# A change to a kernel

A Trainium2 kernel in Tile. Each change is traced through the code before it is run; then its result is given, and at the end why.

## The inputs

From the reference program:

~~~python
D_MODEL = 1024
BATCH = 1
SEQ = 1024
DEPTH = 1
HEAD_DIM = 64
A_Q_HEADS = 8
A_KV_HEADS = 2
A_GROUP = A_Q_HEADS // A_KV_HEADS
A_WINDOW = 128
B_HEADS = 8
B_BRANCHES = ((128, 1), (512, 4), (2048, 16))
ROT_DIM = HEAD_DIM // 4
ROPE_THETA = 500000.0
D_FF = 4 * D_MODEL
A_Q_W = A_Q_HEADS * HEAD_DIM
A_KV_W = A_KV_HEADS * HEAD_DIM
B_W = B_HEADS * HEAD_DIM
MIX_W = A_Q_W + B_W
IN_W = A_Q_W + 2 * A_KV_W + 3 * B_W
N_MOD = 6
BLOCK = 128
EPS = 1e-6
NEG_INF = -1e30
kernel_name = 'hybrid_swa_sink_dilated_sqrelu_block'
_drawn_inputs = setup_inputs
def setup_inputs(seed: int = 0) -> dict:
    key = jax.random.key(seed)
    ks = jax.random.split(key, 17)
    f32 = jnp.float32
    def gain(k, n):
        return 1.0 + 0.05 * jax.random.normal(k, (DEPTH, n), f32)
    x = jax.random.normal(ks[0], (BATCH, SEQ, D_MODEL), f32)
    c = jax.random.normal(ks[1], (BATCH, D_MODEL), f32)
    offsets = jax.random.randint(ks[2], (BATCH, 1), 0, 1024, dtype=jnp.int32)
    positions = offsets + jnp.arange(SEQ, dtype=jnp.int32)[None, :]
    w_ada = jax.random.normal(ks[3], (DEPTH, D_MODEL, N_MOD * D_MODEL), f32) * D_MODEL ** -0.5
    b_ada = 0.02 * jax.random.normal(ks[4], (DEPTH, N_MOD * D_MODEL), f32)
    g_attn_pre = gain(ks[5], D_MODEL)
    g_attn_post = gain(ks[6], D_MODEL)
    w_in = jax.random.normal(ks[7], (DEPTH, D_MODEL, IN_W), f32) * D_MODEL ** -0.5
    sink_a = jax.random.normal(ks[8], (DEPTH, A_Q_HEADS), f32)
    g_mix_a = gain(ks[9], A_Q_W)
    g_mix_b = gain(ks[10], B_W)
    w_out = jax.random.normal(ks[11], (DEPTH, MIX_W, D_MODEL), f32) * MIX_W ** -0.5
    g_mlp_pre = gain(ks[12], D_MODEL)
    g_mlp_post = gain(ks[13], D_MODEL)
    w_up = jax.random.normal(ks[14], (DEPTH, D_MODEL, D_FF), f32) * D_MODEL ** -0.5
    w_down = jax.random.normal(ks[15], (DEPTH, D_FF, D_MODEL), f32) * D_FF ** -0.5
    return {'x': x, 'c': c, 'positions': positions, 'w_ada': w_ada, 'b_ada': b_ada,
            'g_attn_pre': g_attn_pre, 'g_attn_post': g_attn_post, 'w_in': w_in,
            'sink_a': sink_a, 'g_mix_a': g_mix_a, 'g_mix_b': g_mix_b, 'w_out': w_out,
            'g_mlp_pre': g_mlp_pre, 'g_mlp_post': g_mlp_post, 'w_up': w_up, 'w_down': w_down}
def setup_inputs(seed=0):
    import zlib
    import numpy as np
    out = dict(_drawn_inputs(seed))
    spreads = {}
    factors = {'sink_a': 8.0, 'g_mix_a': 2.867, 'g_mix_b': 3.076}
    for name, (base, spread) in spreads.items():
        noise = np.random.default_rng([zlib.crc32(name.encode()), seed]).standard_normal(out[name].shape)
        drawn = base * np.exp(spread * noise) if base else spread * noise
        out[name] = __import__('jax').numpy.asarray(drawn.astype(out[name].dtype))
    for name, factor in factors.items():
        out[name] = (out[name] * factor).astype(out[name].dtype)
    return out
~~~

## The kernel

This version passes the check below. Parts that the changes do not touch are left out, as marked.

~~~python
from contextlib import ExitStack
from functools import partial
import numpy as np
import concourse.bass as bass
import concourse.tile as tile
from concourse import mybir
from concourse._compat import with_exitstack
F32 = mybir.dt.float32
F32R = mybir.dt.float32r
I32 = mybir.dt.int32
BF16 = mybir.dt.bfloat16
AF = mybir.ActivationFunctionType
# ... lines 13 to 15 left out
P = 128
D = 1024
S = 1024
KC = D // P
TB = S // P
# ... lines 21 to 26 left out
def _split_const(value, top, bits, count):
    parts, rest, unit = [], value, 2.0 ** (top - bits)
    for _ in range(count):
        q = np.floor(rest / unit) * unit
        parts.append(float(q))
        rest -= q
        unit /= 2.0 ** bits
    return parts
# ... lines 35 to 53 left out
PARTS_B = (((0, 64, 2, "q", 0, 2), (1, 64, 2, "k", 0, 2)), ((0, 64, 2, "q", 1, 2), (1, 64, 2, "k", 1, 2)), ())
PARTS_A = (((0, 64, 2, "q", 0, 4), (1, 64, 2, "k", 0, 1)), ((0, 128, 1, "q", 1, 2),), ((0, 64, 1, "q", 2, 4),))
FIRST_B = [*range(0, 8), *range(16, 24), *range(8, 16), *range(24, 32)]
ROWS_B = [FIRST_B[r // 2] if r % 2 == 0 else 32 + r // 2 for r in range(64)]
ROWS_A = [r // 4 if r % 4 == 0 else 16 + 3 * (r // 4) + r % 4 - 1 for r in range(64)]
def _columns():
    out = []
    for u in range(6):
        if u > 1:
            q = [512 + 128 * u + 64 * h for h in range(2)]
            k, v = [x + 512 for x in q], [x + 1024 for x in q]
            parts, rows = PARTS_B, ROWS_B
        else:
            g = u
            q, k, v = [256 * g + 64 * h for h in range(4)], [512 + 64 * g], [640 + 64 * g]
            parts, rows = PARTS_A, ROWS_A
        for c in range(3):
            got = [h + d for h in v for d in range(64)] if c == 2 else []
            got = [0] * (P - len(got)) + got
            for p, n, step, whose, row, ds in parts[c]:
# ... lines 74 to 77 left out
def _host(inputs):
# ... lines 79 to 92 left out
    h["positions"] = np.ascontiguousarray(inputs["positions"][0].reshape(TB, P).T)
# ... lines 94 to 137 left out
class Sched:
# ... lines 139 to 149 left out
        o.dur, o.emit, o.deps, o.takes, o.gives = dur, emit, deps, takes, gives
        o.prio, o.after, o.kind, o.ev, o.gone = prio, after, kind, Ev(), False
# ... lines 152 to 154 left out
    def op(self, eng, dur, emit, deps=(), **kw):
        o = self.step(dur, emit, deps, **kw)
        o.alts = None
        if isinstance(eng, str):
            self.queue[eng].append(o)
        else:
            o.alts = dict(zip(eng, zip(dur, emit)))
            for e in eng:
                self.queue[e].append(o)
        return o.ev
# ... lines 165 to 186 left out
    def give_out(self, e, o, start):
# ... lines 188 to 192 left out
        end = start + dur
        if e == "SP":
            self.clk[e] = start + 0.62 * o.n
            self.dma = max(self.dma, start + 1.1) + max(dur, 0.62 * (o.n - 1))
            end = self.dma + 0.8
        else:
            self.clk[e] = end
        o.ev.t = end
        o.ev.eng = e
        o.gone = True
        for r, n in o.gives:
            r.give(end, n, e)
        self.end = end
# ... lines 206 to 281 left out
def t_dv(n):
    return 0.066 + 0.00104 * n
# ... lines 284 to 290 left out
AP_DV = 0.066
@with_exitstack
def hybrid_block(ctx: ExitStack, tc: tile.TileContext, x, positions, w_mod, w_ada, b_ada, g_attn_post, w_in, w_out,
# ... lines 294 to 296 left out
    V, A, G, T = nc.vector, nc.scalar, nc.gpsimd, nc.tensor
# ... lines 298 to 320 left out
    r_u, r_raw, r_h2, r_wo, r_s1, r_pre = Res(0), Res(0), Res(0), Res(0), Res(0), Res(2)
# ... lines 322 to 340 left out
    cosw = const.tile([P, TB, 8], F32, name="cosw")
    sinw = const.tile([P, TB, 2, 8], F32, name="sinw")
    nsink = const.tile([P, 8], F32, name="nsink")
    ssq = const.tile([P, TB], F32, name="ssq")
    rstd = const.tile([P, TB], F32, name="rstd")
# ... lines 346 to 351 left out
    x2_dram = [dram.tile([P, D], F32, name=f"x2_dram{i}") for i in range(TB)]
# ... lines 353 to 375 left out
    def load(emit, nbytes, deps=(), takes=(), prio=5, gives=(), after=None, n=1):
        return op("SP", nbytes / (345e3 if prio > -500 else 370e3), emit, deps, takes=takes, prio=prio, gives=gives, after=after, n=n)
# ... lines 378 to 387 left out
    posi = p0.tile([P, TB], I32, name="posi")
    posf = p0.tile([P, TB], F32, name="posf")
# ... lines 390 to 392 left out
    order0 += [("x", t) for t in range(4, TB)]
    for k in range(1, KC):
        order0 += [(k, 1), (k, 0)] + {1: [("w", 1)], 2: [("w", 2)], 3: [("w", 3)], 4: [("w", 4)], 5: [("w", 5)]}.get(k, [])
    beside = {a for n, a in enumerate(a for a in order0 if a[0] not in ("w", "x")) if n % 3 == 0}
# ... lines 397 to 404 left out
    def in_turn(emit, nbytes, ring):
        before, mine = gone[0], Ev()
# ... lines 407 to 409 left out
        return load(emit, nbytes, [before], takes=[(ring, 1)] if ring else [], prio=pri(), after=issued)
    e_c = load(lambda: nc.sync.dma_start(head[:], consts[:, 0:HEAD]), 106496, prio=pri())
# ... lines 412 to 420 left out
    def load_x(tb):
        def emit():
            x_t[tb] = p0.tile([P, 1024], F32, name="x_sb", tag="x_sb", bufs=TB)
# ... lines 424 to 426 left out
    def load_w(u, i, prio=None, deps=()):
# ... lines 428 to 432 left out
        else:
            w_rawe[u, i] = load(emit, 262144, deps, takes=[(r_wst, 1)], prio=prio)
    def split_w(*a):
# ... lines 436 to 438 left out
        def lo(eng):
# ... lines 440 to 444 left out
        if a[0] == 0:
            w_e[a] = op("DVE", t_dv(512), lo(V), [e], gives=[(r_wst, 1)], prio=0)
        else:
            w_e[a] = op(("DVE", "POOL"), (t_dv(512), t_ptt(512)), (lo(V), lo(G)),
                        [e] + ([e_hl[KC - 1, 1]] if a[0] == 1 else []), gives=[(r_wst, 1)], prio=3)
    e_posi = load(lambda: nc.sync.dma_start(posi[:], positions), 4096, prio=-999.5)
# ... lines 451 to 492 left out
    e_pos = op("DVE", 0.1, lambda: V.tensor_copy(posf[:], posi[:]), [e_posi], prio=1)
    ang = p0.tile([P, TB, 8], F32, name="ang")
    kq = p0.tile([P, TB, 8], F32, name="kq")
    turn_steps = [(0.22, lambda: V.tensor_tensor(ang[:], posf[:].unsqueeze(2).to_broadcast([P, TB, 8]),
                                                 inv_f.unsqueeze(1).to_broadcast([P, TB, 8]), ALU.mult))]
    def turns(inv, parts):
        turn_steps.append((0.2, lambda: V.tensor_scalar(kq[:], ang[:], inv, ROUND, ALU.mult, ALU.add)))
        turn_steps.append((0.2, lambda: V.tensor_scalar(kq[:], kq[:], -ROUND, None, ALU.add)))
        for part in parts:
# ... lines 502 to 555 left out
    def mod_chunk(k, half):
        b = {}
        ks, ts = slice(k * P, (k + 1) * P), slice(4 * half, 4 * half + 4)
# ... lines 559 to 573 left out
        e = op("DVE", t_dv(512), lambda: V.tensor_tensor(hl, b["h"][:], hh.bitcast(F32), ALU.subtract), [eh, e],
               gives=[(r_h, 1)], prio=0)
        e_hh[k, half], e_hl[k, half] = eh, e
    for tb in range(TB):
# ... lines 578 to 586 left out
    e_rope = op("DVE", 0.15, lambda: V.tensor_scalar(sinw[:, :, 0], sinw[:, :, 1], -1.0, None, ALU.mult),
                [e, e_hl[2, 1]], prio=0)
    def tables(groups, place, r_place, r_bank, bank, deps):
        for i in range(2):
            b = {}
            def f_rows(i=i, b=b):
                t = b["t"] = place()[:].rearrange("p (b r) -> p b r", b=TB)
# ... lines 594 to 615 left out
    def evac(u, x, c, get_ps, done, r_bank):
        isb = u > 1
        parts = (PARTS_B if isb else PARTS_A)[c]
        cs = slice(512 * x, 512 * x + 512)
# ... lines 620 to 629 left out
        if c == 0:
# ... lines 631 to 638 left out
            e0 = e_rot[u, x] = op("DVE", 4 * t_dv(512) + 0.3, f_rope, [done] + e_tab[x], takes=[(r_stg, 1)],
# ... lines 640 to 644 left out
        elif parts:
            n = P if c < 2 else parts[-1][1]
# ... lines 647 to 653 left out
            eh = op("ACT", t_ps(512) + AP_COST, f_hi, [done, e_rot[u, x]], takes=[(r_stg, 1)], prio=2)
            el = op("DVE", t_dv(512) + AP_DV, f_lo, [eh], gives=[(r_bank, 1)] if c < 2 else [], prio=2)
        if parts:
            for whose in ("k", "q") if c == 0 else ("q", "k"):
                mine = [a for a in parts if a[3] == whose]
# ... lines 659 to 662 left out
                for s_ in ((0, 1) if not both else (None,)):
# ... lines 664 to 685 left out
                    e = load(f_st, by, [eh if s_ == 0 else el] + ([] if new else [e_new[u, x]]),
# ... lines 687 to 696 left out
        e = op("ACT", t_ps(512), f_vt, [done] + ([el] if parts else []), takes=[(r_vt, 1)], gives=[(r_bank, 1)], prio=2)
# ... lines 698 to 716 left out
        e = load(f_vd, 524288, [e], prio=-11)
# ... lines 718 to 721 left out
        e_vf[u] = load(f_vf, 524288, [e], takes=[(r_vf, 1)], prio=-11)
# ... lines 723 to 728 left out
    def proj_mm(ps, u, c, k, x, part):
        i, n = w_at(u, c, k)
        t, w = slice(k * P, (k + 1) * P), w_hl[u, i]
        n = slice(n * P, n * P + P)
# ... lines 733 to 751 left out
    def first_unit():
# ... lines 753 to 755 left out
        last = {w_at(0, c, k)[0]: i for i, (k, _, _, c) in enumerate(order)}
        accs[FILL] = acc_at[FILL][0].tile([P, 512], F32, name="acc", tag=acc_at[FILL][1])
        acc_at[FILL][2].free.pop()
        for i, (k, part, x, c) in enumerate(order):
# ... lines 760 to 812 left out
    def open_attention():
# ... lines 814 to 830 left out
        e_mask = load(lambda: nc.sync.dma_start(masks[:], consts[:, CW_MB:CW]), 724992, prio=-20)
# ... lines 832 to 845 left out
    def ada_piece(i, eng, accp, psum, r_ps, r_acc=None):
# ... lines 847 to 852 left out
        el = load(f_load, 524288, takes=[(r_stg, 1)], prio=20)
# ... lines 854 to 873 left out
        n0 = (g % 2) * 512
# ... lines 875 to 883 left out
        if row:
            gate, gp = (gate_d[0], g_attn_post) if g < 2 else (gate_d[1], g_mlp_post)
            def f_gl():
                ada.gate[g] = t = stage("gate_st")
                nc.sync.dma_start(t[:, 0:512], b_ada[0:1, col:col + 512].to_broadcast([P, 512]))
                nc.sync.dma_start(t[:, 512:1024], gp[0:1, n0:n0 + 512].to_broadcast([P, 512]))
            eg = load(f_gl, 524288, [e], takes=[(r_stg, 1)], prio=19)
# ... lines 891 to 893 left out
            e1 = op("DVE", t_dv(512), f_g1, [ef, eg], gives=[(r_ps, 1)], prio=4)
# ... lines 895 to 900 left out
            e2 = op("DVE", t_dv(512), f_g2, [e1], prio=4)
            e_mod[g] = load(lambda: nc.sync.dma_start(gate[:, n0:n0 + 512], ada.gate[g][:, 0:512]), 262144, [e2],
                            gives=[(r_stg, 1)], prio=18)
        else:
            k0 = n0 // P
# ... lines 906 to 917 left out
    items = [(u, qb) for u in range(2) for qb in range(TB)]
# ... lines 919 to 977 left out
    def s_far(i, it, rec):
# ... lines 979 to 991 left out
        for g, parts in enumerate(PARTS):
            dur = sum(2 * t_mm(n) for _, _, _, n in parts)
            def f_s(g=g, parts=parts):
# ... lines 995 to 1000 left out
                for w, j, c0, n in parts:
# ... lines 1002 to 1018 left out
            for w, j, _, n in parts:
# ... lines 1020 to 1026 left out
                em = op("DVE", t_dv(n) + 0.05, f_max, [e, e_mask],
                        gives=[(r_s, 1)] if (w, j) == parts[-1][:2] else [], prio=1)
# ... lines 1029 to 1065 left out
        for w in range(2):
            for j in range(4):
# ... lines 1068 to 1071 left out
                rec.e_p[w].append(op(("POOL", "DVE"), (t_pts(n) + 0.05, t_d2(n) + AP_DV + 0.2), (part(G), part(V)), [e], prio=1))
    def s_a_(i, it, rec):
# ... lines 1074 to 1086 left out
        for j in range(2):
# ... lines 1088 to 1098 left out
            e = pe_op("s", 0.47, f_s, deps, takes=[(r_s, 1)],
                      gives=([(r_q, 1)] if qb % 4 == 3 else []) + ([(r_k, 1)] if qb == TB - 1 else []) if j else [],
# ... lines 1101 to 1124 left out
    def t_pv(i, it, rec, ch, nch):
# ... lines 1126 to 1179 left out
        gives = [(r_ph, 1)]
        if last:
            nv = 0 if isb else int(it[1] in (4, TB - 1))
# ... lines 1183 to 1188 left out
        if isb:
# ... lines 1190 to 1198 left out
            e_o[i] = load(lambda: nc.sync.dma_start(o_dram[tp][2 + u, 64 * h:64 * h + 64], ob["ot"][:]), 65536, [e],
                          gives=[(r_ot, 1)], prio=-5)
        else:
# ... lines 1202 to 1216 left out
            e_o[i] = load(f_st, 131072, [e], gives=[(r_ot, 1)], prio=-5, n=2)
    def t_far(i, it, rec, ch, nch):
# ... lines 1219 to 1224 left out
        blocks = [(j0 + d, x) for _, j0, xs in runs for d, x in enumerate(xs)]
        N = len(blocks)
        def f_t():
            p = b["pt"] = pt.tile([P, 512], F32, name="pt_ps", tag="t")
            for n, (j, x) in enumerate(blocks):
# ... lines 1230 to 1245 left out
        def f_pv():
# ... lines 1247 to 1249 left out
            for m, (key, j0, xs) in enumerate(runs):
# ... lines 1251 to 1267 left out
        gives = [(r_ph, 1)]
# ... lines 1269 to 1288 left out
        def stored():
            e_far.t, e_far.eng = sc.end + 1.5, "SP"
        e_o[i] = load(f_st, 131072, [e], gives=[(r_ot, 1)], prio=-5, n=2, after=stored)
# ... lines 1292 to 1301 left out
    def load_wo():
# ... lines 1303 to 1306 left out
        for k in range(KC):
# ... lines 1308 to 1310 left out
            e = load(f_l, 524288, takes=[(r_stg, 1), (r_pre, 1)], prio=-8)
# ... lines 1312 to 1321 left out
            ph2.e_wo[k] = op(("DVE", "POOL"), (t_dv(D) + AP_DV, t_pts(D) + t_ptt(D)), (f_lo, f_lo2), [eh],
                             gives=[(r_stg, 1), (r_pre, 1)], prio=4, crit=-1)
        return True
    def begin_out():
# ... lines 1326 to 1332 left out
        ph2.e_gate = load(f_gate, 524288, [e_mod[0], e_mod[1], ph2.e_left], takes=[(r_stg, 1)], prio=-2.5)
        ph2.tb, ph2.parts = 0, []
# ... lines 1335 to 1360 left out
    def feed_out():
        tb = ph2.tb
        if tb < 2:
            if not ph2.parts:
                ph2.parts = [out_block(0), out_block(1)]
                for p_ in ph2.parts:
                    next(p_)
            if st.att >= 36:
                for p_ in ph2.parts:
                    list(p_)
                ph2.tb = 2
        elif tb < TB and st.att >= (36, 38, 40, 40)[tb // 2] and len(sc.pe.get("dense", [])) <= 10:
            list(out_block(tb))
            ph2.tb += 1
        return ph2.tb == TB
    pairs = []
    def free_pair(i):
        pairs.append(i)
        r_hl.give(sc.end)
# ... lines 1380 to 1382 left out
    def last_chain(b, ey, ex):
        hs = (slice(0, 512), slice(512, 1024))
# ... lines 1385 to 1391 left out
        def norm(col, e0, e1):
            def c(i):
                return b["st"][:, col + i:col + i + 1]
            e0 = op("DVE", 0.1, lambda: V.tensor_scalar(c(0), c(0), 1.0 / D, EPS, ALU.mult, ALU.add), [e0], **kw)
            e1 = op("DVE", 0.2, lambda: V.scalar_tensor_tensor(c(2), c(1), 1.0 / D, c(0), ALU.mult, ALU.add), [e0, e1],
                    **kw)
            eh = op("DVE", 0.1, lambda: V.tensor_scalar(c(1), c(2), -0.5, None, ALU.mult), [e1], **kw)
            e1 = op("ACT", 0.22, lambda: A.activation(c(2), c(2), AF.Sqrt), [e1, eh], **kw)
# ... lines 1400 to 1403 left out
            return op("DVE", 0.65, f1, [e1], **kw)
# ... lines 1405 to 1416 left out
        for i in range(2):
# ... lines 1418 to 1420 left out
            ew.append(op("DVE", t_dv(512) + AP_DV, f_x, [er, eg[i], ex, s0, s1], gives=[(r_stg, 1)] if i else [], **kw))
            es.append(sq(i, 4, [ew[i]] + es))
        e_x2[TB - 1] = load(lambda: nc.sync.dma_start(x2_dram[TB - 1][:], b["y"][:]), 524288, ew, prio=-2)
        er = norm(4, *es)
        return [op("ACT", t_as(512) + AP_COST, lambda: A.mul(b["xn"][:, hs[0]], b["y"][:, hs[0]], b["st"][:, 6:7]), [er],
                   **kw),
                op("DVE", t_d2(512) + AP_DV, lambda: V.tensor_scalar(b["xn"][:, hs[1]], b["y"][:, hs[1]], b["st"][:, 6:7],
                                                                     1.0, ALU.mult, ALU.mult), [er], **kw)]
    def out_block(tb):
        b = {}
        late = tb >= TB - 2
# ... lines 1432 to 1440 left out
        def front(g):
            m0, n = g[0], len(g)
            ks = slice(4 * m0, 4 * m0 + 4 * n)
# ... lines 1444 to 1451 left out
            el = load(f_lo, 262144 * n + 480000, deps + eo.get("ld", []), takes=[] if m0 else [(r_o_, 1)],
# ... lines 1453 to 1467 left out
            e1 = op("DVE", t_dv(512 * n), lambda: V.tensor_tensor(b["hl", m0][1], b["ot"][:, ks],
                                                                  b["hl", m0][0].bitcast(F32), ALU.subtract), [e], prio=2, crit=int(early))
            for m in g:
                eh[m], eo[m] = e, e1
            e = op("ACT", t_sb(512 * n), lambda: A.activation(b["ot"][:, ks], b["ot"][:, ks], AF.Square), [e1], prio=2)
# ... lines 1473 to 1483 left out
            e = pe_op("pm", 0.13 * n, f_pm, [e], takes=[(r_pm, 1)],
                      gives=[(r_u if late else r_o_, 1)] if 1 in g else [])
# ... lines 1486 to 1499 left out
        ex = load(f_lx, 524288, [ph2.e_left], takes=[(r_stg, 1)], prio=-3)
        ey = []
        if early or tb == TB - 1:
# ... lines 1503 to 1506 left out
        for n, m, k in order:
# ... lines 1508 to 1524 left out
            elif (n, m, k) == order[-1]:
                gives = [(r_u if late else ph2.r_ow, 2)]
            last = tb == TB - 1 and n == 1
# ... lines 1528 to 1539 left out
            else:
# ... lines 1541 to 1543 left out
                ey.append(op("DVE", t_dv(512) + AP_DV, f_yb, [e, ea[n], er[1]], gives=[(r_b, 1)], prio=0))
# ... lines 1545 to 1559 left out
        if tb < TB - 1:
            e = op("ACT", t_sb(D) + AP_COST, f_sq(0, True), ey, prio=1)
            e = norm(0, e)
            e = op("DVE", t_dv(D), lambda: V.scalar_tensor_tensor(b["y"][:], b["y"][:], b["st"][:, 1:2], ph2.gate[:],
                                                                  ALU.mult, ALU.mult), [e, ph2.e_gate],
                   prio=1)
            e = op("DVE", t_dv(D), lambda: V.tensor_tensor(b["y"][:], b["y"][:], b["xt"][:], ALU.add), [e, ex],
                   gives=[(r_stg, 1)], prio=1)
            e_x2[tb] = load(lambda: nc.sync.dma_start(x2_dram[tb][:], b["y"][:]), 524288, [e], prio=-2)
# ... lines 1569 to 1577 left out
        ph2.pending_y = getattr(ph2, "pending_y", []) + [(exn[0], exn[1], e_x2[tb], r_u if late else ph2.r_y)]
        et = []
        for kg in range(2):
# ... lines 1581 to 1585 left out
            et.append(pe_op("xt", 0.43, f_t, [exn[kg], ph2.e_open], takes=[(r_t, 1)],
                            gives=[(r_u if tb == TB - 1 else ph2.r_xn, 1)] if kg else []))
        half, tq = divmod(tb, TB // 2)
# ... lines 1589 to 1626 left out
    ml = Tok()
    ml.seq = [(h, p) for h in range(2 * NW) for p in (ORDER if h < 2 * NW - 1 else LAST)]
    ml.fed = ml.begun = ml.done = 0
    ml.y, ml.e_y, ml.st = {}, {}, {}
    halves = {}
    e_sd = {}
    class Join:
        def __init__(self, ring, n, users):
            self.ring, self.n, self.users = ring, n, users
        def hit(self):
            self.users -= 1
            if not self.users:
                if self.ring:
                    self.ring.give(sc.end, self.n)
# ... lines 1641 to 1653 left out
    def load_raw(h, q):
# ... lines 1655 to 1658 left out
        for j in range(2):
# ... lines 1660 to 1668 left out
            t.e_b[q].append(load(emit, 524288, deps, takes=[(r_raw, 1)], prio=50 + h))
    def flat(x):
        return x[:] if len(x.shape) == 2 else x.rearrange("p k n -> p (k n)")
    def split(prio, rec, side, src, deps, free, pieces=None):
        out = rec.hl[side] = [None, None]
        evs = [None, None]
        for i, c in enumerate(pieces or (slice(0, 512),)):
            for j in range(2):
# ... lines 1677 to 1684 left out
                def lo(j=j, c=c):
# ... lines 1686 to 1696 left out
                e1 = op("ACT", t_as(n), hi, d + was[:1] * bool(i), takes=[] if i else [(r_hl, 1)], prio=prio,
                        crit=1 if pieces else 0)
                evs[j] = [e1, op("DVE", t_dv(n), lo, [e1] + was[1:] * bool(i), prio=prio,
# ... lines 1700 to 1715 left out
    def sums(h, p):
# ... lines 1717 to 1720 left out
        if p == "P1":
# ... lines 1722 to 1729 left out
            elif not up_:
                u = half(h - 1)
                t.a, t.e_a, t.ring = dict(u.c), {}, r_u
                t.new = ring_r
            if h == 0 or not up_:
                fr.update({"S1": joins(r_s1 if h else t.ring, 2), "S3": joins(t.ring, 1), "S2": joins(t.ring if h else r_u, 2),
# ... lines 1736 to 1740 left out
        sum_ = partial(add_up, 10 + ml.seq.index((h, p)))
        if p == "P6":
# ... lines 1743 to 1747 left out
            elif own_a:
                sum_(t.a, t.e_a, ea, r_s1, t.new, "S1", "21", "22", ALU.add, [fr["A22"]], None, None)
                sum_(t.a, t.e_a, ea, t.ring, None, "S3", "11", "21", ALU.subtract, [], [[e] for e in t.e_a["S1"]], "21")
                sum_(t.a, t.e_a, ea, t.ring, None, "S2", "S1", "11", ALU.subtract, [fr["S1"]],
                     [x + [t.e_a["S3"][j]] for j, x in enumerate(t.sp["A", "11"])], "11")
# ... lines 1753 to 1759 left out
    def prep(h, p, rec):
# ... lines 1761 to 1765 left out
        pr = 10.5 + ml.seq.index((h, p))
# ... lines 1767 to 1787 left out
    PIECES = (slice(0, 3 * P), slice(3 * P, 4 * P))
    def pair(x):
        return x if len(x.shape) == 3 else two(x)
    def first_sums(t):
        pr = 10 + ml.seq.index((0, "P6"))
# ... lines 1793 to 1796 left out
        for i, c in enumerate(PIECES):
            for j in range(2):
# ... lines 1799 to 1810 left out
                e1 = op("DVE", t_dv(2 * (c.stop - c.start)), f_s1, [t.e_a[q][2 + i] for q in ("21", "22")] +
                        [x for x in [last.get((1, j))] if x], takes=[] if i else [(r_h2, 1)], prio=pr,
                        after=t.free["A22"][j].hit if i else None)
                e2 = op("DVE", t_dv(2 * (c.stop - c.start)), f_s2, [e1, t.e_a["11"][3]] +
                        [x for x in [last.get((2, j))] if x], takes=[] if i else [(r_u, 1)], prio=pr, after=after)
                last[1, j], last[2, j] = e1, e2
                t.e_a["S2"].append(e2)
                if i:
                    t.e_a["S1"].append(e1)
# ... lines 1820 to 1827 left out
    def sc_give(r):
        r.give(sc.end)
    def add_up(prio, tiles, evs, ev, ring, new, out, x, y, alu, free, before, place, crit=0):
# ... lines 1831 to 1846 left out
    def store_parts(rec, p, eA):
        i = ORDER.index(p)
        e_sd[i] = []
        for j in range(2):
            for s in range(2):
                def emit(j=j, s=s):
                    nc.sync.dma_start(s_dram[i][2 * j + s][:], rec.hl["A"][j][s].bitcast(F32))
                e_sd[i].append(load(emit, 524288, [eA[j][s]], prio=30, after=rec.join[j].hit))
    def load_parts(rec, p):
# ... lines 1856 to 1858 left out
        for j in range(2):
# ... lines 1860 to 1864 left out
            evs.append([load(emit, 1048576, e_sd[i][2 * j:2 * j + 2], takes=[(r_hl, 1)], prio=40)])
        return evs
    def load_t4(rec, deps):
        rec.hl["B"] = [[None, None], [None, None]]
        evs = []
        for j in range(2):
# ... lines 1871 to 1875 left out
            evs.append([load(emit, 1048576, e_t4[2 * j:2 * j + 2] + deps, takes=[(r_hl, 1)], prio=40)])
        return evs
    e_t4 = []
    def make_t4(j):
        b, ev = {}, {}
        w = NW - 1
        for q in ("11", "12", "22", "21"):
# ... lines 1883 to 1887 left out
            ev[q] = load(emit, 524288, [], takes=[(r_stg, 1)], prio=60)
        e = ev["11"]
        for x, y in (("12", "11"), ("22", "12"), ("21", "22")):
            e = op("DVE", t_dv(D), lambda x=x, y=y: V.tensor_tensor(b[x][:], b[x][:], b[y][:], ALU.subtract),
                   [e, ev[x]], gives=[(r_stg, 1)], prio=300)
# ... lines 1893 to 1896 left out
        e_t4.append(load(lambda: nc.sync.dma_start(t4_dram[2 * j][:], b["hi"][:]), 524288, [eh], prio=61))
        def f_lo():
            b["lo"] = stage("t4_lo")
            V.tensor_tensor(b["lo"][:].bitcast(F32R), b["21"][:], b["hi"][:], ALU.subtract)
        el = op("DVE", t_dv(D), f_lo, [eh], takes=[(r_stg, 1)], gives=[(r_stg, 1)], prio=300)
        e_t4.append(load(lambda: nc.sync.dma_start(t4_dram[2 * j + 1][:], b["lo"][:]), 524288, [el],
                         gives=[(r_stg, 2)], prio=61))
    def feed_t4():
        n = len(e_t4) // 2
        if ada.i >= 32 and ml.begun >= 26 + 6 * n:
            make_t4(n)
        return len(e_t4) == 4
    def product(h, p):
        t = half(h)
        up_ = h % 2 == 0
        q = ml.seq.index((h, p))
# ... lines 1913 to 1928 left out
        if (h, p) in (ml.seq[-1], (0, "P2")):
            order.sort()
        for m, k in order:
# ... lines 1932 to 1942 left out
            def after(m=m, k=k):
                if (m, k) == order[0]:
                    ml.begun = q + 1
                if m == 3 and k % 2:
                    rec.join[k // 2].hit()
            deps = rec.e_hl[k // 2] + ([t.e_bank[ch][m]] if k == 0 and not starts else [])
            e = dense(0.69, f_mm, deps, takes=[(r_b, 1)] if starts and k == 0 else [], after=after)
            if k == 3:
                t.e_bank[ch][m] = (read_up if up_ else read_down)(h, p, m, e, ps, [(r_b, 1)] if ends else [])
        if q + 1 < len(ml.seq):
            sums(*ml.seq[q + 1])
    def read_up(h, p, m, e, ps, gives):
        t, q = half(h), GOES_TO[p]
        j = m // 2
        first = p in ("P1", "P6", "P5", "P4")
        if first and m == 0:
            t.c[q], t.e_c[q] = [None, None], [None] * 4
        def z():
            if t.c[q][j] is None:
                t.c[q][j] = ring_l(f"u_{q}", F32)
            return two(t.c[q][j])[:, m % 2]
        takes = [(r_u, 1)] if first and m % 2 == 0 else []
        if p == "P4":
            er = op("ACT", t_ps(512), lambda: A.activation(z(), ps[m][:], AF.Relu), [e], takes=takes, gives=gives,
                    prio=0)
            e0 = er
        elif first:
            t.e_c[q][m] = op("ACT", t_ps(512), lambda: A.copy(z(), ps[m][:]), [e], takes=takes, gives=gives, prio=1)
            return t.e_c[q][m]
        else:
            e0 = op("DVE", t_dv(512), lambda: V.tensor_tensor(z(), z(), ps[m][:], ALU.add), [e, t.e_c[q][m]],
                    gives=gives, prio=1)
            er = op("ACT", t_as(512), lambda: A.activation(z(), z(), AF.Relu), [e0], prio=1)
        t.e_c[q][m] = op("ACT", t_as(512), lambda: A.activation(z(), z(), AF.Square), [er], prio=1)
        return e0
    def read_down(h, p, m, e, ps, gives):
        q = GOES_TO[p]
        tb, n = 4 * (int(q[0]) - 1) + m, int(q[1]) - 1
        cs = slice(512 * n, 512 * n + 512)
        def y():
            if tb not in ml.y:
                ml.y[tb] = ring_r(f"yacc{tb}")
            return ml.y[tb][:, cs]
        if (tb, n) not in ml.e_y:
            e = op(("ACT", "DVE"), (t_ps(512), t_dv(512)),
                   (lambda: A.copy(y(), ps[m][:]), lambda: V.tensor_copy(y(), ps[m][:])),
                   [e] + ([ml.e_y[tb, 1 - n]] if (tb, 1 - n) in ml.e_y else []),
                   takes=[(r_h2, 1)] if (tb, 1 - n) not in ml.e_y else [], gives=gives, prio=1)
        else:
            e = op("DVE", t_dv(512), lambda: V.tensor_tensor(y(), y(), ps[m][:], ALU.add), [e, ml.e_y[tb, n]],
                   gives=gives, prio=-1 if (h, p) == ml.seq[-1] else 1)
        ml.e_y[tb, n] = e
        if h == 2 * NW - 1 and p in ("P2", "P3", "P7", "P4"):
            finish(tb, n, e)
        return e
    def finish(tb, n, e):
        first = tb not in ml.st
        s = ml.st.setdefault(tb, Tok())
        cs = slice(512 * n, 512 * n + 512)
        def f_sq():
            if first:
                s.t = small.tile([P, 4], F32, name="st3", tag="st3", bufs=TB)
            A.activation(ph2.junk[:, :512], ml.y[tb][:, cs], AF.Square, accum_out=s.t[:, n:n + 1])
        late = 0 if tb >= TB // 2 and not first else 100
        esq = op("ACT", t_as(512) + 0.19, f_sq, [e] + ([] if first else [s.e0]), prio=1 + late)
        if first:
            s.e0 = esq
            s.n0 = n
            s.yg = {n: lambda: ml.y[tb][:, cs]}
            s.eg = [op("DVE", t_dv(512), lambda: V.tensor_tensor(ml.y[tb][:, cs], ml.y[tb][:, cs], ml.gate[:, cs],
                                                                 ALU.mult), [esq, ml.e_gate], prio=4 + late)]
            def f_lx():
                s.x = stage("x2_sb") if tb < TB // 2 else ring_r("x2_sb")
                nc.sync.dma_start(s.x[:], x2_dram[tb][:])
            r = r_stg if tb < TB // 2 else r_raw
            s.ex = load(f_lx, 524288, [e_x2[tb]], takes=[(r, 1)], prio=900 + tb)
            return
        def f_g():
            s.g = ring_l("yg", F32)
            V.tensor_tensor(s.g[:, 0:512], ml.y[tb][:, cs], ml.gate[:, cs], ALU.mult)
        s.yg[n] = lambda: s.g[:, 0:512]
        s.eg.append(op("DVE", t_dv(512), f_g, [e, ml.e_gate], takes=[(r_u, 1)], prio=1 + late))
        e = op("DVE", 0.16, lambda: V.scalar_tensor_tensor(s.t[:, 2:3], s.t[:, 0:1], D * EPS, s.t[:, 1:2],
# ... lines 2026 to 2040 stand in the diff
            return False
        for q in RAW:
            load_raw(0, q)
        t = half(0)
        t.free.update({"11": joins(r_raw, 2), "T1": joins(r_s1, 2), "B22": joins(r_raw, 3)})
        sum_ = partial(add_up, 9, crit=-1)
        eb = events(0)[1]
        sum_(t.b, t.e_b, eb, r_s1, ring_r, "T1", "12", "11", ALU.subtract, [t.free["11"]], None, None)
        sum_(t.b, t.e_b, eb, r_raw, ring_r, "T2", "22", "T1", ALU.subtract, [t.free["B22"], t.free["T1"]], None, None)
        return True
    def feed_mlp():
        if st.out_done < TB or 0 not in halves:
            return False
        while ml.fed < len(ml.seq) and ml.fed <= ml.begun + 1:
            h, p = ml.seq[ml.fed]
            product(h, p)
            if h + 1 < 2 * NW and p in ("P5", "P7"):
                for q in ("11", "21") if p == "P5" else ("12", "22"):
                    load_raw(h + 1, q)
            ml.fed += 1
        return ml.fed == len(ml.seq)
    def feed_ada2():
        if ada.i < 32:
            if ada.i >= NADA and ml.begun > 8 + 2 * (ada.i - NADA):
                ada_piece(ada.i, V, lambda: stage("ada_acc"),
                          lambda: px.tile([P, 512], F32, name="ada_ps", tag="x"), r_x, r_stg)
                ada.i += 1
            return False
        def f_gate():
            ml.gate = ring_r("gate_m")
            nc.sync.dma_start(ml.gate[:], gate_d[1][:])
        ml.e_gate = load(f_gate, 524288, [e_mod[6], e_mod[7]], takes=[(r_h2, 1)], prio=17)
        return True
    sc.launch += [open_raw, feed_mlp, feed_ada2, feed_t4]
    LEAD = 0.8
    def prefer():
        if st.d < 5.99 and st.d - st.a < LEAD:
            return ("post", "misc", "pm", "mod", "fin", "xt", "tab", "dense", "pv", "s", "t")
        return ("post", "misc", "pm", "mod", "fin", "xt", "tab", "pv", "s", "t", "dense")
    sc.run(prefer)
    left = [o.kind or o.emit for q in list(sc.queue.values()) + list(sc.pe.values()) for o in q]
    assert not left and ml.fed == len(ml.seq) and ml.done == TB, (len(left), left[:5], ml.fed, ml.done, st.__dict__)
def kernel(**inputs):
    import concourse.bacc as _bacc
    import concourse.tile as _tile
    from concourse import mybir as _mybir
    from concourse.bass_utils import run_bass_kernel_spmd as _run
    nc = _bacc.Bacc("TRN2", target_bir_lowering=False, num_devices=1, dynamic_dma_scratch_size=1024)
    arrays, args = {}, []
    for name, a in _host({n: np.asarray(a) for n, a in inputs.items()}).items():
        arrays[f"in_{name}"] = a
        args.append(nc.dram_tensor(f"in_{name}", a.shape, _mybir.dt.from_np(a.dtype), kind="ExternalInput").ap())
    o = nc.dram_tensor("out_x", (1, S, D), F32, kind="ExternalOutput").ap()
    with _tile.TileContext(nc) as tc:
        hybrid_block(tc, *args, o)
    r = _run(nc, [arrays], core_ids=[0])
    return r.results[0]["out_x"]
~~~

## The check

Each version is built for the chip and then run in the instruction-level simulator with its race detector on. The run must end, and the outputs must be finite and agree with the reference within bounds. A version can fail by a data race, a semaphore race, a deadlock, NaN or inf, wrong values, a read of memory that it has not written, or a refusal by the build. The simulator fills memory that was never written with NaN and refuses most reads of bytes that still belong to an earlier tile. Tile gives a tile its slot at its first write; tiles of one tag take their slots in the order in which the code first writes them, while other ready work may be reordered; a deadlock over slots is found when the kernel is built.

## Change 1, to the kernel above

~~~diff
--- before.py
+++ after.py
@@ -2026,15 +2026,19 @@
                                                            ALU.add, ALU.add), [esq, s.e0],
                prio=late)
         e = op("POOL", 0.9, lambda: G.tensor_tensor(s.t[:, 3:4], s.t[:, 2:3], nhalf[:, :1], ALU.pow), [e], prio=0)
-        for i, hf in enumerate((s.n0, 1 - s.n0)):
-            e1 = op("DVE", t_dv(512) + AP_DV, lambda hf=hf: V.scalar_tensor_tensor(
-                s.x[:, 512 * hf:512 * hf + 512], s.yg[hf](), s.t[:, 3:4], s.x[:, 512 * hf:512 * hf + 512],
+        n = 2 if tb == TB - 1 else 1
+        w = 512 // n
+        for i in range(2 * n):
+            hf, lo = (s.n0, 1 - s.n0)[i // n], w * (i % n)
+            c = slice(512 * hf + lo, 512 * hf + lo + w)
+            e1 = op("DVE", t_dv(w) + AP_DV, lambda hf=hf, lo=lo, c=c: V.scalar_tensor_tensor(
+                s.x[:, c], s.yg[hf]()[:, lo:lo + w], s.t[:, 3:4], s.x[:, c],
                 ALU.mult, ALU.add), [e, s.ex] + s.eg, prio=late)
-            def sent(i=i):
-                ml.done += i
-            load(lambda hf=hf: nc.sync.dma_start(out[tb * P:(tb + 1) * P, 512 * hf:512 * hf + 512],
-                                                 s.x[:, 512 * hf:512 * hf + 512]), 262144, [e1],
-                 gives=[(r_u, 1)] if i else [], prio=-1, after=sent)
+            end = i == 2 * n - 1
+            def sent(end=end):
+                ml.done += end
+            load(lambda c=c: nc.sync.dma_start(out[tb * P:(tb + 1) * P, c], s.x[:, c]), 262144 // n, [e1],
+                 gives=[(r_u, 1)] if end else [], prio=-1, after=sent)
     RAW = ("11", "12", "22", "21")
     def open_raw():
         if not hasattr(ph2, "right") or len(e_x2) < 4:
~~~

### Trace

1. Diff inventory, one hunk, inside `finish(tb, n, e)`.
 - `n = 2 if tb == TB - 1 else 1` and `w = 512 // n` are new. `n` is also the parameter of `finish`, the index of the column half.
 - The loop over two halves becomes `for i in range(2 * n)`, with `hf`, `lo` and the column slice `c`.
 - The VectorE operation reads `s.yg[hf]()[:, lo:lo + w]`, `s.t[:, 3:4]` and `s.x[:, c]`, and writes `s.x[:, c]`.
 - `sent` adds `end` to `ml.done`; the store moves `c` columns to `out`; `gives=[(r_u, 1)]` now hangs on `end`.
 - No new tile, tag or PSUM bank.

2. Loop by hand, blocks 0 to 6. n = 1, w = 512, range(2). i = 0 gives hf = s.n0, lo = 0, c = 512*hf .. 512*hf+512. i = 1 gives the other half and `end` true. These are the same slices as before.

3. Loop by hand, block 7. n = 2, w = 256, range(4). i = 0: hf = s.n0, lo = 0. i = 1: hf = s.n0, lo = 256. i = 2: hf = 1 - s.n0, lo = 0. i = 3: the same hf, lo = 256, `end` true. With s.n0 = 0 the slices are 0:256, 256:512, 512:768 and 768:1024, so the row is covered once. With s.n0 = 1 they are 512:768, 768:1024, 0:256, 256:512, again a full cover.

4. Shapes and captures in the loop. `s.yg[hf]()` returns [128, 512], either from `ml.y[tb][:, cs]` or `s.g[:, 0:512]`, and `[:, lo:lo + w]` stays inside it. Input, output and in-place operand are all [128, w] fp32 in SBUF, with a [128, 1] scalar. `hf`, `lo`, `c` and `end` are bound as default arguments, so late emission does not disturb them.

5. Counters. `ml.done += end` adds True once per block, which gives 8 over all blocks, and the closing assertion wants `ml.done == TB`. `gives` releases one `r_u` per block, matching the one taken for `f_g`. Could the last piece be sent before an earlier piece has read `s.g`? The store's scheduling dependency names only its own `e1`, but the e1 operations share the VectorE queue and `prio`, and Tile generates the real slot waits from the accesses. No fault follows from the printed lines here.

6. The rebinding of `n`. Who else uses that name within `finish`? The line is `A.activation(ph2.junk[:, :512], ml.y[tb][:, cs], AF.Square, accum_out=s.t[:, n:n + 1])`, inside `f_sq`. `f_sq` has no default argument for `n`, so it reads the variable of the enclosing call at the time it runs.

7. When does `f_sq` run? `op` does `self.queue[eng].append(o)` and returns `o.ev`; it does not call `emit`. The emission body of the scheduler is left out, but the printed code relies on deferral: `s.t` comes into existence only inside the first `f_sq`, and `s.x` only inside `f_lx`. In addition, `finish` is called from `read_down`, under `feed_mlp`, which the scheduler launches. The whole of `finish` therefore completes, including the assignment to `n`, before its `f_sq` is emitted.

8. First call for a block. It ends at `return` before the new assignment, so its `n` keeps the half index and `f_sq` fills column s.n0. `s.n0 = n` and the dictionary key are evaluated eagerly. This call is sound.

9. Second call. `s.yg[n] = ...` is evaluated before the rebinding and is right. `cs` was computed at entry, so the square reads the right half. Only the accumulator column changes.
 - Block 7: n has become 2, so the sum of squares goes to `s.t[:, 2:3]`. Column 1 - s.n0 receives nothing.
 - Blocks 0 to 6: n has become 1. If the second half is half 1, column 1 is still right. If it is half 0, column 1 is overwritten and column 0 stays unwritten. `GOES_TO` and `LAST` are left out, so which of these holds is not settled. Block 7 does not depend on it.

10. The consumer. `V.scalar_tensor_tensor(s.t[:, 2:3], s.t[:, 0:1], D * EPS, s.t[:, 1:2], ...)` reads columns 0 and 1. For block 7, s.n0 = 0 leaves column 1 unwritten and s.n0 = 1 leaves column 0 unwritten. Does any other line fill it? The printed writers of `s.t` are the two squares (columns s.n0 and 2), this operation (column 2) and the power on GpSimd (column 3). None reaches the missing column.

11. What do those bytes hold? `small.tile([P, 4], F32, name="st3", tag="st3", bufs=TB)` is allocated eight times over eight slots, so no earlier st3 tile has put a sum there. The bytes are either never written, and so NaN, or remains of another tile, whose read is refused. In the first case the NaN goes through the add, `ALU.pow`, and then every column of rows 896 to 1023 of `out`. Both start from a read of memory this tile has not written.

12. Is the misplaced write in column 2 a race? The consumer depends on `[esq, s.e0]` and overwrites column 2 afterwards, and Tile tracks the write after write. The order holds; the value is merely lost.

13. Weighing. The slicing, the counts and the stores are sound. The deciding fault is the late-bound `n` in `f_sq`, met on every schedule for block 7: a sum column is read that nobody wrote. Blocks 0 to 6 may meet the same fault earlier, depending on the unseen order. The NaN in the output is a consequence that comes after the read. The forecast is a failure by a read of unwritten memory, with NaN as the alternative way it may be reported.

Verdict before the run: it reads memory that it has not written, or goes out of bounds (chance of passing: 3 in 100).

### Result

The version read memory that it had not written, or went out of bounds.

~~~text
RuntimeError: Attempt to read data for sbuf tensor st3_9776 (id: 910) accessed memory that's uninitialized
~~~

## Trying a fix

Steps 6 to 10 found this fault: the deferred `f_sq` reads the rebound `n`. The message's st3 is the tile `s.t`, whose missing sum column the consumer reads; 9776 and id 910 are only labels. A separate name for the piece count leaves `n` the half index.

~~~diff
--- before.py
+++ after.py
@@ -2027,16 +2027,16 @@
                prio=late)
         e = op("POOL", 0.9, lambda: G.tensor_tensor(s.t[:, 3:4], s.t[:, 2:3], nhalf[:, :1], ALU.pow), [e], prio=0)
-        n = 2 if tb == TB - 1 else 1
-        w = 512 // n
-        for i in range(2 * n):
-            hf, lo = (s.n0, 1 - s.n0)[i // n], w * (i % n)
+        np_ = 2 if tb == TB - 1 else 1
+        w = 512 // np_
+        for i in range(2 * np_):
+            hf, lo = (s.n0, 1 - s.n0)[i // np_], w * (i % np_)
             c = slice(512 * hf + lo, 512 * hf + lo + w)
             e1 = op("DVE", t_dv(w) + AP_DV, lambda hf=hf, lo=lo, c=c: V.scalar_tensor_tensor(
                 s.x[:, c], s.yg[hf]()[:, lo:lo + w], s.t[:, 3:4], s.x[:, c],
                 ALU.mult, ALU.add), [e, s.ex] + s.eg, prio=late)
-            end = i == 2 * n - 1
+            end = i == 2 * np_ - 1
             def sent(end=end):
                 ml.done += end
-            load(lambda c=c: nc.sync.dma_start(out[tb * P:(tb + 1) * P, c], s.x[:, c]), 262144 // n, [e1],
+            load(lambda c=c: nc.sync.dma_start(out[tb * P:(tb + 1) * P, c], s.x[:, c]), 262144 // np_, [e1],
                  gives=[(r_u, 1)] if end else [], prio=-1, after=sent)
     RAW = ("11", "12", "22", "21")
~~~

With `np_` as the count, `n` stays 0 or 1, so the two squares fill columns 0 and 1 before the consumer reads them. The four slices of block 7 cover the row once, `ml.done` still rises once per block, and no tile is added. The remaining risk is a second fault hidden so far, such as the single `r_u` released with the last store while the pieces differ in order; Tile still orders the accesses themselves. Chance of passing: 94 in 100.

The patched version passed the check.

The run confirms that the renamed count lets the version pass with all four store pieces of block 7 kept; the patched version was not run on a chip. It cures the fault: `n` stays the half index and both sum columns are filled. It adds no order and gives up nothing of the change. The run does not show which block or column the first message concerned.

## Why change 1 failed

Python's late binding decides the case, and the code shows it: a closure that `op` stores reads a variable of its enclosing call when it is emitted, not when it is made. Before the change nothing rebound `n`. A chip would be harmed too: it would lose one half's sum of squares and normalise block 7 with leftover bytes. That was not run.

The trace in hindsight. Steps 6 to 10 decided it. Step 11 is false in one place: "the NaN goes through the add". The run stopped with an error at the read itself, so no NaN was carried on; step 13's "NaN in the output" falls with it. The message calls the bytes uninitialized. The result does not settle step 9's doubt about blocks 0 to 6, which rests on the left-out `GOES_TO` and `LAST`. Step 7 inferred deferral without the scheduler body, though `op` and the creation of `s.t` inside `f_sq` support it. The clean findings of steps 2 to 5 on the slices and counts are borne out by the patched version, which keeps both.

To carry over. When a change adds an assignment to a local name in a function whose lambdas or inner functions are emitted later, check every such closure for a free use of that name, including a parameter of the same name.
